# A change to a kernel

A Trainium2 kernel in Tile for eight cores. Each change is traced through the code before it is run; then its result is given, and at the end why.

## The inputs

From the reference program:

~~~python
D_MODEL = 1024
BATCH = 1
SEQ = 128
DEPTH = 2
DEC_BATCH = 1
DEC_SEQ = 1024
PAST_LEN = 256
GRID_W = 64
N_MIXERS = 2
N_GLA_LAYERS = (DEPTH + N_MIXERS - 1) // N_MIXERS
N_FNET_LAYERS = DEPTH // N_MIXERS
GLA_HEADS = 4
GLA_QK = D_MODEL // 2
GLA_V = D_MODEL
GLA_DK = GLA_QK // GLA_HEADS
GLA_DV = GLA_V // GLA_HEADS
GATE_RANK = 16
GATE_TAU = 16.0
CHUNK = 64
GLA_IN = 2 * GLA_QK + 2 * GLA_V + 2 * GATE_RANK
FNET_GROUPS = 4
FNET_GW = D_MODEL // FNET_GROUPS
FFN_DIM = 2816
CONV_W = 3
EPS = 1e-6
kernel_name = "hybrid_gla_fnet_diffusion_step"
_drawn_inputs = setup_float32
def setup_float32(seed: int = 0) -> dict:
    key = jax.random.key(0)
    ks = jax.random.split(key, 24)
    f32 = jnp.float32
    nrm = lambda k, shape, s: jax.random.normal(k, shape, f32) * s
    D = D_MODEL
    return {
        'x_prompt': nrm(ks[0], (BATCH, SEQ, D), 1.0),
        'x_sample': nrm(ks[1], (DEC_BATCH, DEC_SEQ, D), 1.0),
        'state_gla': nrm(ks[2], (DEC_BATCH, N_GLA_LAYERS, 2, GLA_HEADS, GLA_DK, GLA_DV), 0.5),
        'c': nrm(ks[3], (DEC_BATCH, D), 1.0),
        'c_ctx': nrm(ks[4], (D,), 1.0),
        'norm_mix_g': 1.0 + nrm(ks[5], (DEPTH, D), 0.02),
        'norm_ffn_g': 1.0 + nrm(ks[6], (DEPTH, D), 0.02),
        'w_mod': nrm(ks[7], (DEPTH, D, 6 * D), 0.5 * D ** -0.5),
        'b_mod': nrm(ks[8], (DEPTH, 6 * D), 0.02),
        'gla_w_in': nrm(ks[9], (N_GLA_LAYERS, D, GLA_IN), D ** -0.5),
        'gla_w_g2': nrm(ks[10], (N_GLA_LAYERS, 2, GATE_RANK, GLA_QK), GATE_RANK ** -0.5),
        'gla_b_g': nrm(ks[11], (N_GLA_LAYERS, 2, GLA_QK), 0.1),
        'gla_norm_g': 1.0 + nrm(ks[12], (N_GLA_LAYERS, GLA_DV), 0.02),
        'gla_w_o': nrm(ks[13], (N_GLA_LAYERS, GLA_V, D), GLA_V ** -0.5),
        'fnet_w_in': nrm(ks[14], (N_FNET_LAYERS, D, D), D ** -0.5),
        'fnet_w_o': nrm(ks[15], (N_FNET_LAYERS, D, D), D ** -0.5),
        'ffn_w_up': nrm(ks[16], (DEPTH, D, 2 * FFN_DIM), D ** -0.5),
        'ffn_conv_w': nrm(ks[17], (DEPTH, CONV_W, FFN_DIM), CONV_W ** -0.5),
        'ffn_conv_b': nrm(ks[18], (DEPTH, FFN_DIM), 0.02),
        'ffn_w_down': nrm(ks[19], (DEPTH, FFN_DIM, D), FFN_DIM ** -0.5),
        'final_norm_g': 1.0 + nrm(ks[20], (D,), 0.02),
    }
def setup_float32(seed=0):
    import zlib
    import numpy as np
    out = dict(_drawn_inputs(seed))
    spreads = {}
    factors = {'state_gla': 8.0,
     'norm_ffn_g': 7.225,
     'gla_norm_g': 8.0,
     'ffn_conv_b': 8.0,
     'final_norm_g': 2.946}
    for name, (base, spread) in spreads.items():
        noise = np.random.default_rng([zlib.crc32(name.encode()), seed]).standard_normal(out[name].shape)
        drawn = base * np.exp(spread * noise) if base else spread * noise
        out[name] = __import__('jax').numpy.asarray(drawn.astype(out[name].dtype))
    for name, factor in factors.items():
        out[name] = (out[name] * factor).astype(out[name].dtype)
    return out
def setup_inputs():
    return {k: jnp.asarray(v).astype(jnp.bfloat16) for k, v in setup_float32(0).items()}
~~~

## The kernel

This version passes the check below. Parts that the changes do not touch are left out, as marked.

~~~python
import numpy as np
import ml_dtypes
from concourse import bass, mybir
BF = mybir.dt.bfloat16
F32 = mybir.dt.float32
OP = mybir.AluOpType
AF = mybir.ActivationFunctionType
AX = mybir.AxisListType
ALL = [list(range(8))]
C8 = ("core_a", "core_b", "hbm")
T = 144
FB = [(0, 128), (128, 128), (256, 96)]
def input_shard_spec():
    return {
        "x_prompt": (None, C8, None),
        "x_sample": (None, C8, None),
        "state_gla": (None, None, None, ("core_a", "core_b"), None, "hbm"),
        "c": (None, C8),
        "c_ctx": (C8,),
        "w_mod": (None, C8, None),
        "ffn_conv_w": (None, None, C8),
        "ffn_conv_b": (None, C8),
        "ffn_w_down": (None, C8, None),
    }
def _tables():
# ... lines 26 to 31 left out
    sb = ((p[:, None] >= np.arange(16)[None, :]) & (p[:, None] < 16)).astype(np.float64)
# ... lines 33 to 45 left out
    for par in range(2):
        a2 = 2 * np.pi * ((t[:, None] * (2 * m + par)[None, :]) % 1024) / 1024
        for cs, fn in enumerate((np.cos, np.sin)):
            v = (fn(a2) / 32).reshape(4, 128, 8, 2, 32).transpose(1, 0, 3, 2, 4).reshape(128, 4, 2, 256)
            big[:, :, :, par, cs, :] = v
    return small.astype(ml_dtypes.bfloat16), big.reshape(128, 8192).astype(ml_dtypes.bfloat16)
def kernel(tc, ins, outs):
    nc = tc.nc
    V, S, P, G = nc.vector, nc.scalar, nc.tensor, nc.gpsimd
    ET = mybir.EngineType
    small_np, big_np = _tables()
    small_d = nc.inline_tensor(small_np)
    big_d = nc.inline_tensor(big_np)
    pid = nc.partition_id()
    SYNC = mybir.DependencyInfo(mybir.DependencyClass.Sync, mybir.DependencyReason.DATA)
    with tc.sbuf_pool(name="sb", bufs=1) as sp, tc.psum_pool(name="ps", bufs=8) as pp, \
            tc.manual_schedule(engines={ET.PE, ET.Activation, ET.DVE, ET.SP}):
        def sb(shape, dt=BF, name=None, tag=None, bufs=1):
            return sp.tile(shape, dt, name=name, tag=tag or name, bufs=bufs)
        def ps(dt=F32):
            return pp.tile([128, 512 if dt == F32 else 1024], dt, name="ps", tag="ps")
        def ld(out, in_, eng=None, after=None):
            i = (eng or nc.sync).dma_start(out=out, in_=in_)
            if after is not None:
                tc.add_manual_dep(i.ins, after.ins.name, SYNC)
            return i
        chain = []
        st = {}
        def ldc(out, in_, n=3):
            i = ld(out, in_, after=chain[-n] if len(chain) >= n else None)
            chain.append(i)
            return i
        def coll(dst, src, pat, kind):
            with tc.collective(replica_groups=ALL, shared_outs=[dst], sems=1) as cc:
                (recv,) = cc.sems
                inc = cc.remote_dma_broadcast_einops(dst, src, remote_sem=recv, **{kind: pat})
                cc.wait_inc(recv, inc, acquire=[dst])
        def coll_n(dsts, srcs, kw):
            with tc.collective(replica_groups=ALL, shared_outs=list(dsts), sems=len(dsts)) as cc:
                inc = [cc.remote_dma_broadcast_einops(d, s_, remote_sem=m, **kw) for d, s_, m in zip(dsts, srcs, cc.sems)]
                for d, n, m in zip(dsts, inc, cc.sems):
                    cc.wait_inc(m, n, acquire=[d])
        A2A = {"rearrange": "R p S f -> S p R f"}
        AGP = {"repeat": "R p f -> S p R f"}
        def a2a(dst, src):
            coll(dst, src, "R p S f -> S p R f", "rearrange")
        def ag(dst, src):
            coll(dst, src, "R p f -> S p R f", "repeat")
        def warm(n):
            if n <= 0:
                return
            p = ps()
            for _ in range(n):
                P.matmul(p[:, 0:512], cst[:, 128:256], cst[:, 0:512], start=True, stop=True)
        def TT(o, a, b, op):
            return V.tensor_tensor(o, a, b, op)
        NLE = "natural_log_exp_and_others"
        SIL = "silu_and_others"
        cst = sb([128, small_np.shape[1]], BF, "cst")
        xl = sb([128, 1024], BF, "xl", tag="act", bufs=3)
        xc = sb([16, 1024], BF, "xc", tag="og")
        craw = sb([128, 2], BF, "craw")
        vrows = sb([128, 128], BF, "vrows")
        vrows2 = sb([10, 128], BF, "vrows2")
        cwr = sb([8, 352], BF, "cwr", tag="tmp")
        wm0 = sb([128, 6144], BF, "wm0")
        wqk = sb([128, 8, 1056], BF, "wqk")
        wv = sb([128, 8, 1024], BF, "wv")
        wr = sb([128, 8, 1024], BF, "wr")
        wo = sb([128, 8, 1024], BF, "wo")
        w2 = sb([33, 1024], BF, "w2", tag="A")
        s0 = sb([128, 2, 128], BF, "s0")
        epst = sb([128, 1], F32, "epst")
        V.memset(epst[:], 1e-6)
        V.memset(w2[:], 0.0)
        G1 = sb([128, 5632], BF, "G1", tag="wu")
        vct = sb([128, 1024], BF, "vct")
        ksct = G1[:, 3200:4224].rearrange("p (a t) -> p a t", a=8)
# ... lines 124 to 129 left out
        ld(craw[:, 0:1], ins["c"][0].rearrange("(p a) -> p a", a=1), nc.scalar)
        S.preload_act_table_set(SIL)
        ld(craw[:, 1:2], ins["c_ctx"][:].rearrange("(p a) -> p a", a=1))
        ld(wm0[:, 0:2048], ins["w_mod"][0, :, 0:2048])
# ... lines 134 to 153 left out
        S.activation(sc[:], craw[:], AF.Silu)
        S.preload_act_table_set(NLE)
        MOD = sb([128, 96, 2], F32, "MOD")
        BM = sb([128, 128], F32, "BM")
# ... lines 158 to 160 left out
        def mods_part(b0, b1, w, cs):
            p = ps()
            for b in range(b0, b1):
                P.matmul(p[:, (b - b0) * 2:(b - b0) * 2 + 2], w[:, (b % 48) * 128 - cs:(b % 48) * 128 + 128 - cs], sc[:], start=True, stop=True)
            return V.tensor_copy(mp[:, b0:b1, :].rearrange("p a b -> p (a b)"), p[:, 0:(b1 - b0) * 2])
        def mods_ag(b0, b1):
            n = (b1 - b0) * 2
            ag(mall[:, :, 0:n], mp[:, b0:b1, :].rearrange("p a b -> p (a b)"))
        def mods_sum(b0, b1):
            n = (b1 - b0) * 2
            mv = MOD[:, b0:b1, :].rearrange("p a b -> p (a b)")
            V.tensor_reduce(mv, mall[:, :, 0:n].rearrange("p r f -> p f r"), AX.X, OP.add)
            TT(MOD[:, b0:b1, :], MOD[:, b0:b1, :], BM[:, b0:b1].unsqueeze(2).to_broadcast([128, b1 - b0, 2]), OP.add)
# ... lines 174 to 213 left out
        def rstd_of(sqv, w, out, n=1024.0):
            p = ps()
            for k in range(8):
                P.matmul(p[:, 0:w], ones, sqv[:, k, :], start=(k == 0), stop=(k == 7))
            S.activation(out, p[:, 0:w], AF.Ln, bias=epst[:], scale=1.0 / n)
            S.activation(out, out, AF.Exp, scale=-0.5)
        def gain(l, j, goff):
            g = sb([128, 8, 2], F32, f"G{l}{j}")
            b0 = l * 48 + (j + 1) * 8
            V.scalar_tensor_tensor(g[:], MOD[:, b0:b0 + 8, :], 1.0, BM[:, goff:goff + 8].unsqueeze(2).to_broadcast([128, 8, 2]), OP.add, OP.mult)
            b1 = l * 48 + j * 8
            return g, MOD[:, b1:b1 + 8, :]
        g, bb = gain(0, 0, 96)
        hT = sb([128, 8, T], BF, "h")
# ... lines 228 to 232 left out
        TT(hT[:, :, 128:144], hct[:], bb[:, :, 1:2].to_broadcast([128, 8, 16]), OP.add)
        def proj(w, c0, rhs, nb, evict, group=2, wd=T):
            for b in range(0, nb, group):
                p = ps()
                for i in range(group):
                    for k in range(8):
                        P.matmul(p[:, i * wd:(i + 1) * wd], w[:, k, c0 + (b + i) * 128:c0 + (b + i + 1) * 128], rhs(k), start=(k == 0), stop=(k == 7))
                evict(b, p)
        p = ps()
# ... lines 242 to 251 left out
        gm = sb([128, 8 * T], F32, "gm", tag="xg")
        gl_ = sb([128, 8 * T], F32, "gl_", tag="yrA")
        PP = sb([128, 2, 4 * T + 1], F32, "PP", tag="u")
        V.memset(PP[:, 0, 0:1], 0.0)
        V.memset(PP[:, 1, 0:1], 0.0)
        for z in range(2):
            for i0 in (0, 2):
                p = ps()
                for i in range(2):
                    s = z * 4 + i0 + i
                    P.matmul(p[:, i * T:(i + 1) * T], w2[:, s * 128:(s + 1) * 128], glr[:], start=True, stop=True)
                c0, c1 = (z * 4 + i0) * T, (z * 4 + i0 + 2) * T
                S.activation(gl_[:, c0:c1], p[:, 0:2 * T], AF.Abs)
# ... lines 265 to 271 left out
        KS = G1[:, 1152:2176].rearrange("p (a t) -> p a t", a=8)
        kst = G1[:, 2176:3200].rearrange("p (a t) -> p a t", a=8)
        El = G1[:, 4224:5248].rearrange("p (a t) -> p a t", a=8)
        KSC = G1[:, 5248:5376].rearrange("p (a t) -> p a t", a=8)
        hk = lambda k: hT[:, k, :]
        f2 = lambda ap: ap.rearrange("p a t -> p (a t)")
        proj(wqk, 512, hk, 4, lambda b, p: S.copy(f2(qk[:, 4 + b:6 + b, :]), p[:, 0:2 * T]))
        DD1 = sb([128, 2, 8, 128], F32, "DD1", tag="HA")
        DD2 = sb([128, 2, 8, 128], F32, "DD2", tag="HB")
# ... lines 281 to 284 left out
        EAB = sb([128, 4, 8, 128], BF, "EAB", tag="yrB")
# ... lines 286 to 289 left out
        QS = sb([128, 8, 128], BF, "QS", tag="act", bufs=3)
        W3 = sb([128, 3072], BF, "W3", tag="wd")
        QD, KD, XL = (W3[:, i * 1024:(i + 1) * 1024].rearrange("p (a t) -> p a t", a=8) for i in range(3))
        QC = sb([128, 8, 16], BF, "QC")
        KDC = sb([128, 8, 16], BF, "KDC")
        r16 = 1.0 / 16
        PSz = [PP[:, z, 0:576].rearrange("p (s t) -> p s t", t=T) for z in range(2)]
        PIz = [PP[:, z, 1:577].rearrange("p (s t) -> p s t", t=T) for z in range(2)]
        bc = lambda ap, n: ap.to_broadcast([128, 4, n])
        zsl = [slice(0, 4), slice(4, 8)]
        ql, kl = qk[:, 0:4, 0:128], qk[:, 4:8, 0:128]
        qc, kc = qk[:, 0:4, 128:144], qk[:, 4:8, 128:144]
        M_ = lambda o, a, b: TT(o, a, b, OP.mult)
        vt = sb([128, 1024], BF, "vt", tag="act", bufs=3)
        def vproj(b):
            p = ps()
            for i in range(2):
                for k in range(8):
                    P.matmul(p[:, i * T:(i + 1) * T], wv[:, k, (b + i) * 128:(b + i + 1) * 128], hT[:, k, :], start=(k == 0), stop=(k == 7))
            S.copy(f2(vT[:, b:2 + b, :]), p[:, 0:2 * T])
        def GD(z):
            zs, X, PS_, PI_ = zsl[z], (PIz if z == 0 else PSz)[z], PSz[z], PIz[z]
            GT = lambda o, a, b: G.tensor_tensor(o, a, b, OP.subtract)
            for i in range(2):
                GT(Dd[:, zs, 64 * i:64 * i + 64], X[:, :, 64 * i:64 * i + 64], bc(PI_[:, :, 64 * i + 31:64 * i + 32], 64))
            GT(Dl[:, zs, :], X[:, :, 0:128], bc(PI_[:, :, 63:64], 128))
            if z == 1:
                GT(D2[:, zs, :], X[:, :, 0:128], bc(PI_[:, :, 127:128], 128))
                GT(Dc2[:, zs, :], X[:, :, 128:144], bc(PI_[:, :, 143:144], 16))
            else:
                GT(D1[:, zs, :], X[:, :, 0:128], bc(PS_[:, :, 0:1], 128))
                GT(Dc1[:, zs, :], X[:, :, 128:144], bc(PS_[:, :, 128:129], 16))
        for z in range(2):
            zs, X, PS_, PI_ = zsl[z], (PIz if z == 0 else PSz)[z], PSz[z], PIz[z]
            zc = slice(z * 4 * T, (z + 1) * 4 * T)
            V.tensor_tensor_scan(PP[:, z, 1:577], gm[:, zc], gl_[:, zc], 0.0, OP.add, OP.subtract)
            if z == 0:
# ... lines 327 to 333 left out
                vproj(4)
            else:
                TT(D1[:, zs, :], X[:, :, 0:128], bc(PS_[:, :, 0:1], 128), OP.subtract)
                TT(Dc1[:, zs, :], X[:, :, 128:144], bc(PS_[:, :, 128:129], 16), OP.subtract)
# ... lines 338 to 352 left out
        for b in range(8):
            P.transpose(pv[:, b * 128:(b + 1) * 128], vT[:, b, 0:128], ident)
        S.copy(vt[:, 0:512], pv[:, 0:512])
        S.copy(vt[:, 512:1024], pv[:, 512:1024])
        S.activation(dec[:], dec[:], AF.Exp, scale=r16)
        pkc = ps(BF)
# ... lines 359 to 361 left out
        for b in range(8):
            P.transpose(pvc[0:16, b * 128:(b + 1) * 128], vT[:, b, 128:144], ident)
        Us2 = sb([128, 2, 8, 130], F32, "Us2", tag="ysA")
        Ur2 = sb([128, 2, 8, 130], F32, "Ur2", tag="ysB")
        UsL32, UsC32, UrL32, UrC32 = Us2[:, 0], Us2[:, 1], Ur2[:, 0], Ur2[:, 1]
# ... lines 367 to 370 left out
        for h in range(4):
            p = ps()
            for z in range(2):
                P.matmul(p[:, z * 256:(z + 1) * 256], kst[:, 4 * z + h, :], vt[:, h * 256:(h + 1) * 256], start=True, stop=True)
            o = UsL[:, 2 * h:2 * h + 2, 0:256].rearrange("p a (z d) -> p z a d", z=2)
            i = p[:].rearrange("p (z a d) -> p z a d", z=2, a=2)
            ev = (S.copy if h % 2 == 0 else V.tensor_copy)(o, i)
        a2a(UrL32, UsL32)
        ld(wm0[:, 2048:5120], ins["w_mod"][0, :, 2048:5120], after=ev)
        ld(wo[:, :, 0:256], wov[:, :, 0:256])
# ... lines 381 to 383 left out
        V.tensor_scalar(Dc2[:, 4:8, :], Dc2[:, 4:8, :], 1280.0, None, OP.min)
        S.copy(f2(ksct[0:16]), pkc[0:16, :])
        S.copy(vct[0:16, :], pvc[0:16, :])
        S.copy(xT[:, :, 0:128], px[:].rearrange("p (k t) -> p k t", k=8))
# ... lines 388 to 390 left out
        RS = sb([128, 8, T], BF, "RS")
        proj(wr, 0, hk, 8, lambda b, p: rsb.append(p))
        S.activation(Ep, Dd, AF.Exp, scale=r16)
        S.activation(Em, Dd, AF.Exp, scale=-r16)
# ... lines 395 to 406 left out
        def chain_step(ch, c, eng=V):
            src, dst, u = (c, c + 1, c) if ch % 2 == 0 else (8 - c, 7 - c, 7 - c)
            eng.scalar_tensor_tensor(Sh[ch][:, dst, :], Sh[ch][:, src, :], dcv[ch // 2][:, u, ch % 2:ch % 2 + 1], (UrL, UrC)[ch // 2][:, u, (ch % 2) * 128:(ch % 2) * 128 + 128], OP.mult, OP.add)
# ... lines 410 to 412 left out
        for n in (3, 2, 2):
# ... lines 414 to 419 left out
            c0 += n
        a2a(Sall[:, 0], SsL)
        S.activation(E1[:, 0:4, :], D1[:, 0:4, :], AF.Exp, scale=r16)
        S.activation(E2[:, 4:8, :], D2[:, 4:8, :], AF.Exp, scale=-r16)
# ... lines 424 to 434 left out
        def ctx_chain(c0, c1):
            for c in range(c0, c1):
                for ch in range(2, 4):
                    chain_step(ch, c)
            st["cc"] = V.tensor_copy(SsC[:, c0:c1, 0:128], Sh[2][:, c0:c1, :])
            V.tensor_copy(SsC[:, 8 - c1:8 - c0, 128:256], Sh[3][:, 9 - c1:9 - c0, :])
        A = sb([128, 8, 128], BF, "A")
# ... lines 442 to 444 left out
        for z in range(2):
            p = ps()
            for h in range(4):
                s = 4 * z + h
                P.matmul(p[:, h * 128:(h + 1) * 128], KD[:, s, :], QD[:, s, :], start=True, stop=True)
            for h in range(4):
                s = 4 * z + h
                P.matmul(p1[:, s * 64:(s + 1) * 64], XL[:, s, :], XL[:, s, 64:128] if z == 0 else XL[:, s, 0:64], start=True, stop=True)
            evA = TT(A[:, 4 * z:4 * z + 4, :], p[:].rearrange("p (h t) -> p h t", h=4), mask[z].unsqueeze(1).to_broadcast([128, 4, 128]), OP.mult)
        ld(wo[:, :, 512:768], wov[:, :, 512:768], after=evA)
        ld(wo[:, :, 768:1024], wov[:, :, 768:1024])
        p1v = p1[:].rearrange("p (s t) -> p s t", s=8)
        S.copy(A[0:64, 0:4, 64:128], p1v[0:64, 0:4])
        V.tensor_copy(A[64:128, 4:8, 0:64], p1v[64:128, 4:8])
        warm(5)
        S.preload_act_table_set(SIL)
        for i in range(4):
            S.activation(f2(RS[:, 2 * i:2 * i + 2, :]), rsb[i][:, 0:2 * T], AF.Silu)
        M_(QS[:, z0, :], ql, E1[:, z0, :])
        evq = M_(QS[:, z1, :], ql, E2[:, z1, :])
        def ctx_prep():
            M_(QC[:, z0, :], qc, Ec1[:, z0, :])
            M_(QC[:, z1, :], qc, Ec2[:, z1, :])
            M_(KDC[:, z0, :], kc, Ecd[:, z0, :])
            M_(KDC[:, z1, :], kc, Ecd[:, z1, :])
        def ctx_qk():
            p = ps()
            for s in range(8):
                P.matmul(p[0:16, s * 16:(s + 1) * 16], KDC[:, s, :], QC[:, s, :], start=True, stop=True)
            for z in range(2):
                TT(Ac[0:16, 4 * z:4 * z + 4, :], p[0:16, 64 * z:64 * z + 64].rearrange("p (h t) -> p h t", h=4), mask16[z][0:16].unsqueeze(1).to_broadcast([16, 4, 16]), OP.mult)
# ... lines 476 to 487 left out
        HALF = ((0, 64), (64, 80), (64, 64), (128, 16), (64, 40), (104, 40))
        PARTS = (((0, 64, 0),), ((0, 64, 0), (64, 80, 1)), ((0, 64, 0),), ((0, 16, 1),), ((0, 40, 0),), ((0, 24, 0), (24, 40, 1)))
        orstd = sb([128, 4, T], F32, "orstd")
        def o_mm(gr):
            c0, w = HALF[gr]
            p = ps()
            vv, AA, qq, ss, cc = (vct, Ac, QC, SaC, 0) if gr == 3 else (vt, A, QS, SaL, c0)
            for blk in range(8):
                h = blk // 2
                o = p[:, blk * w:(blk + 1) * w]
                for z in range(2):
                    P.matmul(o, vv[:, blk * 128:(blk + 1) * 128], AA[:, 4 * z + h, cc:cc + w], start=(z == 0), stop=False)
                for z in range(2):
                    P.matmul(o, ss[:, blk, z * 128:(z + 1) * 128], qq[:, 4 * z + h, cc:cc + w], start=False, stop=(z == 1))
            pv = p[:, 0:8 * w].rearrange("p (b t) -> p b t", b=8)
            return pv
        def o_sq(gr, pv):
            c0, w = HALF[gr]
            S.activation(osq[:, :, c0:c0 + w], pv, AF.Square)
        def o_norm(gr):
            c0, w = HALF[gr]
            p = ps()
            for h in range(4):
                for a in range(2):
                    P.matmul(p[:, h * w:(h + 1) * w], ones, osq[:, 2 * h + a, c0:c0 + w], start=(a == 0), stop=(a == 1))
            rv = orstd[:, :, c0:c0 + w]
            S.activation(rv, p[:, 0:4 * w].rearrange("p (h t) -> p h t", h=4), AF.Ln, bias=epst[:], scale=1.0 / 256)
            S.activation(rv, rv, AF.Exp, scale=-0.5)
        def o_mul(gr, pv):
            c0, w = HALF[gr]
            ot = sb([128, 8, 80], F32, "ot", tag="tmp")
            for a in range(2):
                TT(ot[:, a:8:2, 0:w], pv[:, a:8:2, :], orstd[:, :, c0:c0 + w], OP.mult)
            TT(og[:, :, c0:c0 + w], ot[:, :, 0:w], RS[:, :, c0:c0 + w], OP.mult)
        def gadd(hf, d0, nd, pv, l, j, vsq=False):
            c0, w = HALF[hf]
            tmp = sb([128, 8, 80], F32, "tmp")
            gt = MOD[:, l * 48 + j * 8 + d0:l * 48 + j * 8 + d0 + nd, :]
            for a, b, g in PARTS[hf]:
                TT(tmp[:, 0:nd, a:b], pv[:, :, a:b], gt[:, :, g:g + 1].to_broadcast([128, nd, b - a]), OP.mult)
            xv = xT[:, d0:d0 + nd, c0:c0 + w]
            st["ev"] = TT(xv, tmp[:, 0:nd, 0:w], xv, OP.add)
            if vsq:
                TT(sq[:, d0:d0 + nd, c0:c0 + w], xv, xv, OP.mult)
            else:
                S.activation(sq[:, d0:d0 + nd, c0:c0 + w], xv, AF.Square)
        def proj_half(hf, w_, src, evict, part=None):
            c0, w = HALF[hf]
            nd = 8 if w <= 40 else 4
            for d0 in (range(0, 8, nd) if part is None else (4 * part,) if nd == 4 else (0,) if part == 0 else ()):
                p = ps()
                for i in range(nd):
                    for k in range(8):
                        P.matmul(p[:, i * w:(i + 1) * w], w_[:, k, (d0 + i) * 128:(d0 + i + 1) * 128], src[:, k, c0:c0 + w] if src.shape[2] == T else src[:, k, :], start=(k == 0), stop=(k == 7))
                evict(d0, nd, p[:, 0:nd * w].rearrange("p (d t) -> p d t", d=nd))
        def norm_half(hf, gb, dst, w0=4, w1=0, mid=None):
# ... lines 544 to 555 left out
            for a, b, q in PARTS[hf]:
                st["hC"] = TT(dst[:, :, a:b], xgv[:, :, a:b], bb[:, :, q:q + 1].to_broadcast([128, 8, b - a]), OP.add)
        def hhalf(hf):
            return sb([128, 8, HALF[hf][1]], BF, f"h{'AB'[hf]}", tag=("vct", "hB")[hf])
        def ffn_in(hf, gb, w0, w1):
            hh = hhalf(hf)
            norm_half(hf, gb, hh, w0, w1)
            w = HALF[hf][1]
            H = sb([128, 8, 8 * w], BF, f"H{'AB'[hf]}", tag=f"H{'AB'[hf]}")
            ag(H[:], f2(hh[:]))
            return H[:].rearrange("p r (k t) -> p r k t", k=8)
        def load_up(l, after=None):
            wu = sb([128, 8, 2, 352], BF, f"wu{l}", tag="wu")
            src = ins["ffn_w_up"][l].rearrange("(k p) n -> p k n", p=128)
            ld(wu[:, :, 0, :], src[:, :, bass.ds(pid * 352, 352)], after=after)
            ld(wu[:, :, 1, :], src[:, :, bass.ds(pid * 352 + 2816, 352)])
            return wu
        def load_down(l):
            wd = sb([128, 3, 1024], BF, f"wd{l}", tag="wd")
            ld(wd[:, 0:2, :], ins["ffn_w_down"][l, 0:256].rearrange("(b p) n -> p b n", p=128))
            ld(wd[0:96, 2, :], ins["ffn_w_down"][l, 256:352, :])
            return wd
        wu0 = load_up(0, evq)
        h0 = sb([128, 1152], BF, "h0", tag="h")
        HB0 = sb([128, 5120], BF, "HB0", tag="HB")
        HA0 = sb([128, 4096], BF, "HA0", tag="HA")
        Hs = {0: HA0[:], 2: HB0[:, 0:4096], 3: HB0[:, 4096:5120]}
        hs = {0: h0[:, 0:512], 2: h0[:, 512:1024], 3: h0[:, 1024:1152]}
        Hk = {g: Hs[g].rearrange("p (r k t) -> p r k t", r=8, k=8) for g in Hs}
        hv = {g: hs[g].rearrange("p (k t) -> p k t", k=8) for g in hs}
        def ffn0_ag(g):
            ag(Hs[g].rearrange("p (r f) -> p r f", r=8), hs[g])
        def uc_mm():
            for h in range(4):
                p = ps()
                for z in range(2):
                    P.matmul(p[:, z * 256:(z + 1) * 256], ksct[:, 4 * z + h, :], vct[:, h * 256:(h + 1) * 256], start=True, stop=True)
                pu.append(p)
        pu = []
        pvA = o_mm(0)
        o_sq(0, pvA)
        S.preload_act_table_set(NLE)
        uc_mm()
        o_norm(0)
# ... lines 600 to 605 left out
        for h in range(4):
            o = UsC[:, 2 * h:2 * h + 2, 0:256].rearrange("p a (z d) -> p z a d", z=2)
            S.copy(o, pu[h][:].rearrange("p (z a d) -> p z a d", z=2, a=2))
        a2a(UrC32, UsC32)
        ld(wm0[:, 5120:6144], ins["w_mod"][0, :, 5120:6144])
        warm(1)
# ... lines 612 to 617 left out
        gb0 = gain(0, 3, 112)
        ga = lambda g: lambda d0, nd, pv: gadd(g, d0, nd, pv, 0, 2)
        proj_half(0, wo, og, ga(0))
        norm_half(0, gb0, hv[0], 0, 4, lambda: o_mul(2, pvB))
        ffn0_ag(0)
        V.memset(Sh[2][:, 0, :], 0.0)
# ... lines 624 to 626 left out
        fov = ins["fnet_w_o"][0].rearrange("(k p) n -> p k n", p=128)
        ld(fo[:, :, 0:512], fov[:, :, 0:512], after=st["cc"])
        proj_half(2, wo, og, ga(2))
        norm_half(2, gb0, hv[2], 5, 2, lambda: ctx_chain(2, 4))
        ffn0_ag(2)
        ctx_chain(4, 8)
        ctx_prep()
        a2a(Sall[:, 1], SsC)
        S.copy(fin[:, 0:128], Sh[2][:, 8, :])
        S.copy(fin[:, 128:256], Sh[3][:, 0, :])
        gate = []
        epst2 = ssq[:, 0:1]
        def cwb(l, b):
            n = FB[b][1]
            return [BM2[0:n, 10 + b * 8 + l * 3 + t:11 + b * 8 + l * 3 + t] for t in range(3)] + [BM2[0:n, 16 + b * 8 + l:17 + b * 8 + l]]
        def up_mm(wu, b, w, rhs, out):
            o, n = FB[b]
            for k in range(8):
                P.matmul(out[0:n], wu[:, k, w, o:o + n], rhs(k), start=(k == 0), stop=(k == 7))
        def conv_lat(l, b, p):
            n = FB[b][1]
            w0, w1, w2_, cb_ = cwb(l, b)
            act = sb([128, 8, 64], F32, "act", tag="act", bufs=3)
            src = p[0:n, :].rearrange("p (r t) -> p r t", t=64)
            dst = act[0:n]
            st["cv"] = S.activation(dst, src, AF.Identity, bias=cb_, scale=w1)
            V.scalar_tensor_tensor(dst[:, :, 1:64], src[:, :, 0:63], w0, dst[:, :, 1:64], OP.mult, OP.add)
            V.scalar_tensor_tensor(dst[:, :, 0:63], src[:, :, 1:64], w2_, dst[:, :, 0:63], OP.mult, OP.add)
            return act
        def fin_lat(b, act, pg, u):
            n = FB[b][1]
            sa = sb([128, 8, 64], BF, "sa", bufs=2)
            S.activation(sa[0:n], act[0:n], AF.Silu)
            TT(u[0:n, b, :, 0:64], sa[0:n], pg[0:n, :].rearrange("p (r t) -> p r t", t=64), OP.mult)
        def up_lat(l, wu, H, u, bs=(0, 1, 2)):
            for b in bs:
                pa, pg = ps(), ps()
                up_mm(wu, b, 0, lambda k: H[:, :, k, 0:64], pa)
                up_mm(wu, b, 1, lambda k: H[:, :, k, 0:64], pg)
                fin_lat(b, conv_lat(l, b, pa), pg, u)
        def up_ctx(l, wu, H):
            bk = []
            cb = sb([128, 3, 130], F32, "cb", tag="act", bufs=3)
            actc = sb([128, 3, 128], F32, "actc", tag="act", bufs=3)
            V.memset(cb[:, :, 0:130:129], 0.0)
            for b in range(3):
                n = FB[b][1]
                w0, w1, w2_, cb_ = cwb(l, b)
                p = ps()
                for w in range(2):
                    up_mm(wu, b, w, lambda k: H[:, :, k, :], p[:, w * 128:(w + 1) * 128])
                bk.append(p)
                S.copy(cb[0:n, b, 1:129], p[0:n, 0:128])
                S.activation(actc[0:n, b], cb[0:n, b, 1:129], AF.Identity, bias=cb_, scale=w1)
            return bk, actc, cb
        def conv_ctx(l, actc, cb):
            for b in range(3):
                n = FB[b][1]
                w0, w1, w2_, cb_ = cwb(l, b)
                ac, c = actc[0:n, b], cb[0:n, b]
                V.scalar_tensor_tensor(ac, c[:, 0:128], w0, ac, OP.mult, OP.add)
                V.scalar_tensor_tensor(ac, c[:, 2:130], w2_, ac, OP.mult, OP.add)
        def fin_ctx(bk, actc, u):
            sac = sb([128, 3, 128], BF, "sac", tag="sa", bufs=2)
            S.activation(sac[:, 0:2], actc[:, 0:2], AF.Silu)
            S.activation(sac[0:96, 2], actc[0:96, 2], AF.Silu)
            for b in range(3):
                n = FB[b][1]
                TT(u[0:n, b, :, 64:80], sac[0:n, b].rearrange("p (r t) -> p r t", t=16), bk[b][0:n, 128:256].rearrange("p (r t) -> p r t", t=16), OP.mult)
        def down_d(wd, uv, d, dst, e):
            w = uv.shape[3]
            p = ps()
            for b, (o, n) in enumerate(FB):
                P.matmul(p[:, 0:8 * w], wd[0:n, b, d * 128:(d + 1) * 128], uv[0:n, b], start=(b == 0), stop=(b == 2))
            e(dst, p[:, 0:8 * w].rearrange("p (r t) -> p r t", t=w))
        def sum_pe(gr, yr, l):
            w = HALF[gr][1]
            p = ps()
            for r in range(8):
                P.matmul(p[:, 0:8 * w], ident, yr[:, r, :], start=(r == 0), stop=(r == 7))
            gadd(gr, 0, 8, p[:, 0:8 * w].rearrange("p (d t) -> p d t", d=8), l, 5)
        def sum_tree(yr, d0, l):
            t2 = sb([128, 2, 256], F32, "t2", tag="act", bufs=3)
            TT(yr[:, 0:4], yr[:, 0:4], yr[:, 4:8], OP.add)
            TT(t2[:], yr[:, 0:2], yr[:, 2:4], OP.add)
            TT(t2[:, 0], t2[:, 0], t2[:, 1], OP.add)
            gadd(0, d0, 4, t2[:, 0].rearrange("p (d t) -> p d t", d=4), l, 5, True)
        def new_u():
            U = sb([128, 3456], BF, "u", tag="u")
            return U[:, 0:1536].rearrange("p (b r t) -> p b r t", b=3, r=8), U[:, 1536:3456].rearrange("p (b r t) -> p b r t", b=3, r=8)
        def ffn(l, wu, wd, uA, uB, HC, pre_sum, norm):
            bk, actc, cb = up_ctx(l, wu, HC)
            pre_sum()
            YSA = sb([128, 2, 8, 256], BF, "YSA", tag="ysA")
            YRA = sb([128, 2, 8, 256], BF, "YRA", tag="yrA")
            YSB = sb([128, 2, 8, 320], BF, "YSB", tag="ysB")
            YRB = sb([128, 2, 8, 320], BF, "YRB", tag="yrB")
            for d in range(8):
                down_d(wd, uA, d, YSA[:, d // 4, :, (d % 4) * 64:(d % 4) * 64 + 64], S.copy if d % 2 else V.tensor_copy)
                if d == 0:
                    conv_ctx(l, actc, cb)
                if d == 1:
                    fin_ctx(bk, actc, uB)
                if d % 4 == 3:
                    a2a(YRA[:, d // 4], YSA[:, d // 4])
            S.preload_act_table_set(NLE)
            for d in range(16):
                g = d // 8
                down_d(wd, uB[:, :, :, 40 * g:40 * g + 40], d % 8, YSB[:, g, :, (d % 8) * 40:(d % 8) * 40 + 40], S.copy)
                if d % 8 == 7:
                    a2a(YRB[:, g], YSB[:, g])
                if d == 1:
                    sum_tree(YRA[:, 0], 0, l)
                if d == 6:
                    sum_tree(YRA[:, 1], 4, l)
            r0 = norm(0)
            sum_pe(4, YRB[:, 0], l)
            r0(0)
            st["evB"] = st["ev"]
            if l == 0:
                load_tab()
            r4 = norm(4)
            sum_pe(5, YRB[:, 1], l)
            r0(1)
            r5 = norm(5)
            r4(0)
            r4(1)
            r5(0)
            r5(1)
        fw = sb([128, 8, 1024], BF, "fw", tag="wqk")
        wm1 = sb([128, 6144], BF, "wm1", tag="wr")
        fall = sb([128, 8, 256], BF, "fall", tag="yrB")
        def mid_up0():
            ld(wm1[:], ins["w_mod"][1], after=st["cv"])
            ld(fw[:], ins["fnet_w_in"][0].rearrange("(k p) n -> p k n", p=128))
        def mid_up1():
            st["wd"] = load_down(0)
            state_out()
            ld(fo[:, :, 512:1024], fov[:, :, 512:1024], after=st["hC"])
        def load_tab():
            tab = sb([128, 4, 2, 2, 2, 256], BF, "tab", tag="wo")
            st["tab"] = tab
            tv = tab[:].rearrange("p a b c d e -> p (a b c d e)")
            for i in range(2):
                ld(tv[:, 4096 * i:4096 * i + 4096], big_d[:, 4096 * i:4096 * i + 4096], after=st["evB"] if i == 0 else None)
            ld(cst[:, 544:1824], small_d[:, 544:1824])
        def state_out():
            for z in range(2):
                for h in range(4):
                    ld(outs[2][0, 0, z, h].rearrange("k (a d) -> k a d", a=2), fall[:, 2 * h:2 * h + 2, z * 128:(z + 1) * 128])
        def mid_down0():
            mods_part(40, 48, wm0, 0)
            mods_part(48, 96, wm1, 0)
            mods_ag(40, 96)
        def pre_sum0():
            mods_sum(40, 96)
            st["gb"] = gain(1, 0, 104)
            st["gb2"] = gain(1, 3, 120)
        ur = []
        ub = {}
        def fnet_norm(g):
            if g == 0:
                hh = hhalf(0)
                ub[0] = sb([128, 8, 104], BF, "us0", tag="h")
                ur.append(sb([128, 8, T], BF, "ur", tag="og"))
            elif g == 4:
                st["h45"] = sb([128, 2, 8, 40], BF, "h45", tag="hB")
                hh = st["h45"][:, 0]
            else:
                hh = st["h45"][:, 1]
            norm_half(g, st["gb"], hh, 0, 3 if g == 5 else 0)
            def rest(part):
                if g == 5 and part == 0:
                    ub[5] = sb([128, 8, 40], BF, "us5", tag="orstd")
                u_ = ub[5][:] if g == 5 else ub[0][:, :, HALF[g][0]:HALF[g][0] + HALF[g][1]]
                proj_half(g, fw, hh, lambda d0, nd, pv: S.copy(u_[:, d0:d0 + nd, :], pv), part)
                if part == 0:
                    return
                if g == 4:
                    a2a(ur[0][:, :, 0:104], ub[0][:])
                if g == 5:
                    warm(7)
                    a2a(ur[0][:, :, 104:144], u_)
            return rest
        uA, uB = new_u()
        Ha = lambda k: Hk[0][:, :, k, :]
        pg, ac = [], []
        def upa(b, w):
            p = ps()
            up_mm(wu0, b, w, Ha, p)
            if w:
                pg.append(p)
            else:
                ac.append(conv_lat(0, b, p))
        upa(0, 0)
        upa(0, 1)
        ag(fall[:], fin[:])
        upa(1, 0)
        mid_up0()
        ctx_qk()
        upa(1, 1)
        upa(2, 0)
        pvC = o_mm(3)
        o_sq(3, pvC)
        upa(2, 1)
        o_norm(3)
        o_mul(3, pvC)
        pa, pgb = ps(), ps()
        up_mm(wu0, 0, 0, lambda k: Hk[2][:, :, k, :], pa)
        proj_half(3, wo, og, ga(3))
        up_mm(wu0, 0, 1, lambda k: Hk[2][:, :, k, :], pgb)
        norm_half(3, gb0, hv[3], 0)
        ffn0_ag(3)
        mid_up1()
        mid_down0()
        S.preload_act_table_set(SIL)
        for b in range(3):
            fin_lat(b, ac[b], pg[b], uA)
        fin_lat(0, conv_lat(0, 0, pa), pgb, uB)
        up_lat(0, wu0, Hk[2], uB, (1,))
        up_lat(0, wu0, Hk[2], uB, (2,))
        ffn(0, wu0, st["wd"], uA, uB, Hk[3], pre_sum0, fnet_norm)
        ur, tab = ur[0], st["tab"]
        uc = sb([128, 128], BF, "uc", tag="QC")
        V.tensor_copy(uc[:].rearrange("p (r t) -> p r t", t=16), ur[:, :, 128:144])
        nid = sb([128, 128], BF, "nid", tag="Ec1")
        V.tensor_scalar(nid[:], ident, -1.0, None, OP.mult)
        uab = sb([128, 2, 512], BF, "uab", tag="A")
        uct = sb([128, 128], BF, "uct", tag="KDC")
        for sg, mt in enumerate((ident, nid[:])):
            p = ps()
            for r in range(4):
                P.matmul(p[:, r * 128:(r + 1) * 128], ur[:, r, 0:128], ident, start=True, stop=False)
                P.matmul(p[:, r * 128:(r + 1) * 128], ur[:, 4 + r, 0:128], mt, start=False, stop=True)
            (V.tensor_copy if sg else S.copy)(uab[:, sg, :], p[:])
        pt2 = ps(BF)
        P.transpose(pt2[:, 0:128], uc[:], ident)
        warm(2)
        VS0 = sb([128, 8, 2, 64], BF, "VS0", tag="ysA")
        VS1 = sb([128, 8, 2, 80], BF, "VS1", tag="ysB")
        VR0 = sb([128, 8, 2, 64], BF, "VR0", tag="yrA")
        VR1 = sb([128, 8, 2, 80], BF, "VR1", tag="yrB")
        f3 = lambda ap: ap.rearrange("p r a t -> p r (a t)")
        for hf, VS, VR in ((0, VS0, VR0), (1, VS1, VR1)):
            for cs_ in range(2):
                p = ps()
                for par in range(2):
                    for t in range(4):
                        P.matmul(p[:, par * 256:par * 256 + 256], uab[:, par, t * 128:(t + 1) * 128], tab[:, t, hf, par, cs_, :], start=(t == 0), stop=(t == 3))
                ev = (V.tensor_copy if cs_ else S.copy)(VS[:, :, cs_, 0:64].rearrange("p r (j a) -> p a r j", a=2), p[:].rearrange("p (a r j) -> p a r j", a=2, r=8))
            a2a(f3(VR[:]), f3(VS[:]))
            if hf == 0:
                S.copy(uct[:], pt2[:, 0:128])
                for cs_ in range(2):
                    p = ps()
                    P.matmul(p[:, 0:128], uct[:], (cxT, sxT)[cs_], start=True, stop=True)
                    V.tensor_copy(VS1[:, :, cs_, 64:80], p[:, 0:128].rearrange("p (r t) -> p r t", t=16))
        fT = sb([128, 8, T], BF, "fT", tag="RS")
        def chdft(hf, VR):
            c0, w = HALF[hf]
            for g0 in ((0,) if hf == 0 else (0, 2)):
                ng = 4 if hf == 0 else 2
                p = ps()
                for gi in range(ng):
                    for o in range(2):
                        n = 0
                        for tb, cs_ in ((ccT, 0), (scT, 1)):
                            for c in range(2):
                                P.matmul(p[:, (gi * 2 + o) * w:(gi * 2 + o + 1) * w], tb[:, c, o * 128:(o + 1) * 128], VR[:, 2 * (g0 + gi) + c, cs_, :], start=(n == 0), stop=(n == 3))
                                n += 1
                pv = p[:, 0:2 * ng * w].rearrange("p (b t) -> p b t", t=w)
                S.copy(fT[:, 2 * g0:2 * g0 + 2 * ng, c0:c0 + w], pv)
        wu1 = load_up(1, ev)
        wd1 = load_down(1)
        warm(4)
        chdft(0, VR0)
        proj_half(0, fo, fT, lambda d0, nd, pv: gadd(0, d0, nd, pv, 1, 2))
        chdft(1, VR1)
        HA1 = ffn_in(0, st["gb2"], 0, 0)
        proj_half(1, fo, fT, lambda d0, nd, pv: gadd(1, d0, nd, pv, 1, 2))
        HB1 = ffn_in(1, st["gb2"], 4, 2)
        S.preload_act_table_set(SIL)
        def final(hf):
            c0, w = HALF[hf]
            if hf == 0:
                yT = hhalf(0)
            elif hf == 4:
                st["h45"] = sb([128, 2, 8, 40], BF, "y45", tag="hB")
                yT = st["h45"][:, 0]
            else:
                yT = st["h45"][:, 1]
            xgv = xg2[:, :, c0:c0 + w]
            TT(xgv, xT[:, :, c0:c0 + w], BM2[:, 0:8].unsqueeze(2).to_broadcast([128, 8, w]), OP.mult)
            rs = sb([128, T], F32, "rstd", bufs=2)
            rstd_of(sq[:, :, c0:c0 + w], w, rs[:, 0:w])
            TT(yT[:, :, :], xgv, rs[:, 0:w].unsqueeze(1).to_broadcast([128, 8, w]), OP.mult)
            yl = sb([64, 2, 512], BF, f"yl{hf}", tag={0: "og", 4: "RS", 5: "h"}[hf])
            ya = sb([w, 2, 8, 512], BF, f"ya{hf}", tag={0: "wv", 4: "wqk", 5: "wr"}[hf])
            def rest(part):
                if part:
                    return
                for i in range(2):
                    pt = ps(BF)
                    for k in range(4):
                        P.transpose(pt[0:w, k * 128:(k + 1) * 128], yT[:, 4 * i + k, :], ident)
                    (V.tensor_copy if i else S.copy)(yl[0:w, i], pt[0:w, 0:512])
                coll_n([ya[:, i] for i in range(2)], [yl[0:w, i] for i in range(2)], AGP)
                nl = 24 if hf == 5 else w
                for i in range(2):
                    ov = outs[1][0].rearrange("(r p) d -> p r d", p=128)
                    ld(ov[c0:c0 + nl, :, 512 * i:512 * i + 512], ya[0:nl, i])
                    if hf == 5:
                        ld(outs[0][0].rearrange("(r p) d -> p r d", p=16)[:, :, 512 * i:512 * i + 512], ya[24:40, i])
            return rest
        uA1, uB1 = new_u()
        up_lat(1, wu1, HA1, uA1)
        up_lat(1, wu1, HB1, uB1)
        ffn(1, wu1, wd1, uA1, uB1, HB1[:, :, :, 64:80], lambda: None, final)
~~~

## The check

Each version is built for the chip and then run in the instruction-level simulator with its race detector on. The run must end, and the outputs must be finite and agree with the reference within bounds. A version can fail by a data race, a semaphore race, a deadlock, NaN or inf, wrong values, a read of memory that it has not written, or a refusal by the build. The simulator fills memory that was never written with NaN and refuses most reads of bytes that still belong to an earlier tile. Tile gives a tile its slot at its first write; tiles of one tag take their slots in the order in which the code first writes them, while other ready work may be reordered; a deadlock over slots is found when the kernel is built. The race detector takes semaphore waits and drains, with what follows from them, as order. Queue order serves between TensorE's matmuls and transposes, except in the row-tile case below; on another engine it does not order a compute instruction's write after an earlier compute instruction's read, whatever the distance. It also counts as data races, when nothing orders them, two engines on one PSUM bank and 32-partition quadrant, reads included; two matmuls from different row tiles of one tiling mode into one bank and quadrant; and two Pool instructions in which different Q7 cores both read or both write the same 16 partitions, the cores being counted from each operand's start partition. A wait on an engine's compute instruction covers its earlier compute instructions. Most reads of SBUF or PSUM bytes last written under another tensor's name are refused, padding included.

## Change 1, to the kernel above

~~~diff
--- before.py
+++ after.py
@@ -82,7 +82,7 @@
                 cc.wait_inc(recv, inc, acquire=[dst])
         def coll_n(dsts, srcs, kw):
             with tc.collective(replica_groups=ALL, shared_outs=list(dsts), sems=len(dsts)) as cc:
-                inc = [cc.remote_dma_broadcast_einops(d, s_, remote_sem=m, **kw) for d, s_, m in zip(dsts, srcs, cc.sems)]
+                inc = [cc.remote_dma_broadcast_einops(d, s_, remote_sem=m, **k) for d, s_, m, k in zip(dsts, srcs, cc.sems, kw)]
                 for d, n, m in zip(dsts, inc, cc.sems):
                     cc.wait_inc(m, n, acquire=[d])
         A2A = {"rearrange": "R p S f -> S p R f"}
@@ -714,40 +714,42 @@
         def new_u():
             U = sb([128, 3456], BF, "u", tag="u")
             return U[:, 0:1536].rearrange("p (b r t) -> p b r t", b=3, r=8), U[:, 1536:3456].rearrange("p (b r t) -> p b r t", b=3, r=8)
-        def ffn(l, wu, wd, uA, uB, HC, pre_sum, norm):
-            bk, actc, cb = up_ctx(l, wu, HC)
-            pre_sum()
+        def down_A(wd, uA):
             YSA = sb([128, 2, 8, 256], BF, "YSA", tag="ysA")
             YRA = sb([128, 2, 8, 256], BF, "YRA", tag="yrA")
+            for d in range(8):
+                down_d(wd, uA, d, YSA[:, d // 4, :, (d % 4) * 64:(d % 4) * 64 + 64], V.tensor_copy if d % 4 == 1 else S.copy)
+                if d % 4 == 3:
+                    a2a(YRA[:, d // 4], YSA[:, d // 4])
+            return YRA
+        def ffn(l, wu, wd, YRA, uB, HC, norm):
+            bk, actc, cb = up_ctx(l, wu, HC)
             YSB = sb([128, 2, 8, 320], BF, "YSB", tag="ysB")
             YRB = sb([128, 2, 8, 320], BF, "YRB", tag="yrB")
-            for d in range(8):
-                down_d(wd, uA, d, YSA[:, d // 4, :, (d % 4) * 64:(d % 4) * 64 + 64], S.copy if d % 2 else V.tensor_copy)
+            for d in range(16):
+                g = d // 8
+                down_d(wd, uB[:, :, :, 40 * g:40 * g + 40], d % 8, YSB[:, g, :, (d % 8) * 40:(d % 8) * 40 + 40], S.copy)
                 if d == 0:
                     conv_ctx(l, actc, cb)
                 if d == 1:
                     fin_ctx(bk, actc, uB)
-                if d % 4 == 3:
-                    a2a(YRA[:, d // 4], YSA[:, d // 4])
-            S.preload_act_table_set(NLE)
-            for d in range(16):
-                g = d // 8
-                down_d(wd, uB[:, :, :, 40 * g:40 * g + 40], d % 8, YSB[:, g, :, (d % 8) * 40:(d % 8) * 40 + 40], S.copy)
-                if d % 8 == 7:
-                    a2a(YRB[:, g], YSB[:, g])
-                if d == 1:
-                    sum_tree(YRA[:, 0], 0, l)
-                if d == 6:
+                    S.preload_act_table_set(NLE)
                     sum_tree(YRA[:, 1], 4, l)
-            r0 = norm(0)
+                if d == 7:
+                    a2a(YRB[:, 0], YSB[:, 0])
+                if d == 11:
+                    r0 = norm(0)
+            tail = norm(-1, YRB[:, 1], YSB[:, 1])
+            if not tail:
+                a2a(YRB[:, 1], YSB[:, 1])
+            r0(0)
+            r0(1)
             sum_pe(4, YRB[:, 0], l)
-            r0(0)
             st["evB"] = st["ev"]
             if l == 0:
                 load_tab()
             r4 = norm(4)
             sum_pe(5, YRB[:, 1], l)
-            r0(1)
             r5 = norm(5)
             r4(0)
             r4(1)
@@ -784,7 +786,9 @@
             st["gb2"] = gain(1, 3, 120)
         ur = []
         ub = {}
-        def fnet_norm(g):
+        def fnet_norm(g, *a):
+            if g < 0:
+                return False
             if g == 0:
                 hh = hhalf(0)
                 ub[0] = sb([128, 8, 104], BF, "us0", tag="h")
@@ -844,8 +848,11 @@
             fin_lat(b, ac[b], pg[b], uA)
         fin_lat(0, conv_lat(0, 0, pa), pgb, uB)
         up_lat(0, wu0, Hk[2], uB, (1,))
+        YRA0 = down_A(st["wd"], uA)
         up_lat(0, wu0, Hk[2], uB, (2,))
-        ffn(0, wu0, st["wd"], uA, uB, Hk[3], pre_sum0, fnet_norm)
+        pre_sum0()
+        sum_tree(YRA0[:, 0], 0, 0)
+        ffn(0, wu0, st["wd"], YRA0, uB, Hk[3], fnet_norm)
         ur, tab = ur[0], st["tab"]
         uc = sb([128, 128], BF, "uc", tag="QC")
         V.tensor_copy(uc[:].rearrange("p (r t) -> p r t", t=16), ur[:, :, 128:144])
@@ -906,7 +913,10 @@
         proj_half(1, fo, fT, lambda d0, nd, pv: gadd(1, d0, nd, pv, 1, 2))
         HB1 = ffn_in(1, st["gb2"], 4, 2)
         S.preload_act_table_set(SIL)
-        def final(hf):
+        def final(hf, *a):
+            if hf < 0:
+                st["tailB"] = a
+                return True
             c0, w = HALF[hf]
             if hf == 0:
                 yT = hhalf(0)
@@ -930,7 +940,10 @@
                     for k in range(4):
                         P.transpose(pt[0:w, k * 128:(k + 1) * 128], yT[:, 4 * i + k, :], ident)
                     (V.tensor_copy if i else S.copy)(yl[0:w, i], pt[0:w, 0:512])
-                coll_n([ya[:, i] for i in range(2)], [yl[0:w, i] for i in range(2)], AGP)
+                if hf == 0:
+                    coll_n([st["tailB"][0]] + [ya[:, i] for i in range(2)], [st["tailB"][1]] + [yl[0:w, i] for i in range(2)], [A2A, AGP, AGP])
+                else:
+                    coll_n([ya[:, i] for i in range(2)], [yl[0:w, i] for i in range(2)], [AGP, AGP])
                 nl = 24 if hf == 5 else w
                 for i in range(2):
                     ov = outs[1][0].rearrange("(r p) d -> p r d", p=128)
@@ -940,5 +953,9 @@
             return rest
         uA1, uB1 = new_u()
         up_lat(1, wu1, HA1, uA1)
-        up_lat(1, wu1, HB1, uB1)
-        ffn(1, wu1, wd1, uA1, uB1, HB1[:, :, :, 64:80], lambda: None, final)
+        up_lat(1, wu1, HB1, uB1, (0,))
+        YRA1 = down_A(wd1, uA1)
+        up_lat(1, wu1, HB1, uB1, (1,))
+        sum_tree(YRA1[:, 0], 0, 1)
+        up_lat(1, wu1, HB1, uB1, (2,))
+        ffn(1, wu1, wd1, YRA1, uB1, HB1[:, :, :, 64:80], final)
~~~

### Trace

**Step 1. Hunks in order.**
- `coll_n`: `**kw` becomes one pattern dict per entry, through `zip(dsts, srcs, cc.sems, kw)`.
- `down_A` splits YSA/YRA (tags `ysA`, `yrA`) and their two `a2a` calls out of `ffn`; evictions go to DVE for d = 1, 5 and otherwise to ACT.
- `ffn`: receives YRA; `conv_ctx`, `fin_ctx`, the NLE preload and the second `sum_tree` move into the 16-trip loop; `norm(0)` runs at d = 11; `r0(0)`, `r0(1)` run before `sum_pe(4)`; the second YRB exchange depends on `tail`.
- `fnet_norm`: returns False for g < 0.
- Layer 0 call site: `down_A`, `pre_sum0`, first `sum_tree` ahead of `ffn`.
- `final`: g < 0 stores `st["tailB"]` and returns True; hf = 0 sends three exchanges in one collective.
- Layer 1 call site: `up_lat` split around `down_A` and `sum_tree`.

**Step 2. `coll_n` arguments.** Do list lengths agree, or does `zip` drop one? At hf = 0, dsts are YRB half, ya 0, ya 1; srcs are YSB half, yl 0, yl 1; kw is `[A2A, AGP, AGP]`; `sems=len(dsts)` is 3. At hf = 4 and 5 every list has 2 entries. The comprehension's `k` is local to it. The YRB pair is `[128, 8, 320]` to `[128, 8, 320]` under `R p S f -> S p R f`, the pattern `a2a` already passes to `coll`. The ya pairs are `[64, 512]` to `[64, 8, 512]`. Each destination has its own semaphore, so no wait can be met by another entry's increment; each is acquired by name. `A2A` had no printed user before; any call of `coll_n` in left-out lines cannot be judged.

**Step 3. Is YRB[:, 1] delivered before it is read?** Layer 0: `norm(-1, ...)` gives False, so `a2a(YRB[:, 1], YSB[:, 1])` runs right after trip 15, whose eviction fills columns 280 to 320 of YSB half 1. Layer 1: `tail` is True, and `r0(0)` calls `coll_n` with the stored pair. `sum_pe(5, YRB[:, 1], l)` follows `r0(0)` in both layers, and `acquire=[d]` orders the receipt before that read. `st["tailB"]` is set before `r0(0)` reads it. `r0` is bound at d = 11, before use.

**Step 4. uA and uB inputs.** Does `down_A` read u before it is written? Layer 0: the `fin_lat(b, ac[b], pg[b], uA)` loop fills blocks 0, 1, 2 earlier. Layer 1: `up_lat(1, wu1, HA1, uA1)` does. wd comes from `mid_up1` or `load_down(1)`, both earlier. For the 16-trip loop, g = 0 reads columns 0:40, written by `fin_lat` as `0:64`, with the `(2,)` block done before `ffn`. In trip 0, trip 1 and middle trip 7 `down_d` reads no context column. Trip 8 is the first to read 40:80, and `fin_ctx` wrote 64:80 at d = 1. Block 2 uses only 96 rows on both sides. No unwritten byte appears here.

**Step 5. MOD for the early sum.** `gadd(0, d0, 4, ..., l, 5, True)` reads MOD 40:44 at layer 0. Could it precede the summation? `pre_sum0()` stands on the line above `sum_tree(YRA0[:, 0], 0, 0)` and runs `mods_sum(40, 96)`. Layer 1 needs 88:92, covered by the same call. Its gains are also ready before `fnet_norm` uses `st["gb"]`.

**Step 6. In-place tree beside the second exchange.** `TT(yr[:, 0:4], yr[:, 0:4], yr[:, 4:8], OP.add)` writes YRA half 0 while half 1 may still arrive. The halves are disjoint 4096-byte ranges. Half 0 was acquired by its own collective, and nobody sends into it again. The second tree at d = 1 takes half 1 after its own acquire. Both stay on DVE, with Tile supplying the waits.

**Step 7. norm(0) at d = 11.** It needs xT and sq for columns 0:64 in all 8 blocks. Blocks 0:4 come from the tree before `ffn`, 4:8 from the tree at d = 1; both pass `vsq=True`, so DVE writes sq. `sum_pe(4)` later touches columns 64:104 only. Part of `norm_half` is left out; its visible signature takes hf = 0 unchanged. In `final`, `rstd_of(sq[:, :, c0:c0 + w]...)` reads those same 64 columns. This closes on the two tree calls.

**Step 8. ACT table.** Can Ln or Silu meet the wrong set? The last Silu is in `fin_ctx` at d = 1; the NLE preload follows directly; Ln and Exp first come at d = 11. The copies between are Copy, which the Trainium skill's ScalarE page lists as filler in every set. `up_ctx` uses Identity, filler as well, before that.

**Step 9. Slots.** Tag `act`, 3 buffers: layer 1 runs act for block 1, t2, act for block 2, then cb, actc, then t2 at d = 1. Each act is last read by its own `fin_lat`; cb and actc are last read at d = 0 and 1, before the second t2 is written. PSUM: the three `bk` banks are held through d = 0 and d = 1, so at most five are needed around them, of 8. A wait cycle needs DVE blocked on YRA while its sender needs this DVE later: the sends rely on YSA evictions at d = 1 and 5, earlier on DVE than the tree. That ordering admits no cycle.

**Step 10. Reused tags.** `ysA`/`yrA` in layer 1 held VS0 and VR0; VR0 is last read in `chdft(0, VR0)`, before `down_A`. Tag `vct` held the layer's previous hA or vct, whose readers precede `norm(0)`. Tag `h` held h0, sent by `ffn0_ag(3)` earlier. `yrB` held fall; `state_out` precedes it. Tag `og` for yl0 held ur, last read before the transforms. Sizes do not grow.

**Step 11. r0(1) moved early.** In `fnet_norm`, `r0(0)` and `r0(1)` write us0 columns 0:64 in two groups of four; `a2a(ur[0][:, :, 0:104], ub[0][:])` fires only in `r4(1)`, after columns 64:104 are filled by `r4(0)` and `r4(1)`. `st["evB"]` is taken right after `sum_pe(4)`, whose `gadd` sets `st["ev"]`. In `final`, `r0(1)` returns at `if part`.

**Step 12. Engines.** The new DVE and ACT evictions read PSUM and write bf16 SBUF, legal for both; the collectives use SBUF only. The exclusive-bank rule of the Trainium skill's PSUM page is respected, as each bank has one evicting engine after its matmuls.

**Step 13. Weighing.** No fault was reached. The riskiest new access is `sum_pe(5, YRB[:, 1], l)` in layer 1, whose data now arrive in a collective with two gathers of another shape; `cc.wait_inc(m, n, acquire=[d])` per destination closes it. What remains open is unseen `coll_n` callers and the builder's view of three mixed patterns. The forecast is a pass.

Verdict before the run: it passes the check (chance of passing: 85 in 100).

### Result

The version passed the check.

## Why change 1 passed

A near version read memory that it had not written, or went out of bounds:

~~~text
concourse.bass_interp.WorkerFailure: Worker process crashed during simulation: 3 (exit code 1), 5 (exit code 1), 6 (exit code 1), 7 (exit code 1)
Worker 3 raised RuntimeError: Attempt to read data for sbuf tensor MOD_152 (id: 25) accessed memory that's uninitialized
(The other workers' errors are in this exception's `raised`, and on stderr.)
~~~

From that version to this one:

~~~diff
--- before.py
+++ after.py
@@ -723,7 +723,6 @@
                     a2a(YRA[:, d // 4], YSA[:, d // 4])
             return YRA
-        def ffn(l, wu, wd, YRA, uB, HC, pre_sum, norm):
+        def ffn(l, wu, wd, YRA, uB, HC, norm):
             bk, actc, cb = up_ctx(l, wu, HC)
-            pre_sum()
             YSB = sb([128, 2, 8, 320], BF, "YSB", tag="ysB")
             YRB = sb([128, 2, 8, 320], BF, "YRB", tag="yrB")
@@ -852,6 +851,7 @@
         YRA0 = down_A(st["wd"], uA)
         up_lat(0, wu0, Hk[2], uB, (2,))
+        pre_sum0()
         sum_tree(YRA0[:, 0], 0, 0)
-        ffn(0, wu0, st["wd"], YRA0, uB, Hk[3], pre_sum0, fnet_norm)
+        ffn(0, wu0, st["wd"], YRA0, uB, Hk[3], fnet_norm)
         ur, tab = ur[0], st["tab"]
         uc = sb([128, 128], BF, "uc", tag="QC")
@@ -959,3 +959,3 @@
         sum_tree(YRA1[:, 0], 0, 1)
         up_lat(1, wu1, HB1, uB1, (2,))
-        ffn(1, wu1, wd1, YRA1, uB1, HB1[:, :, :, 64:80], lambda: None, final)
+        ffn(1, wu1, wd1, YRA1, uB1, HB1[:, :, :, 64:80], final)
~~~

The most fragile place is the early `sum_tree(YRA0[:, 0], 0, 0)`. It calls `gadd(0, d0, 4, ..., l, 5, True)`, which reads the gate `MOD[:, 40:44, :]`. The printed writer of that range is `mods_sum(40, 96)`, inside `pre_sum0`. Here `pre_sum0()` stands on the line above, so `MOD` is written first and Tile orders the read after it.

The near version called `pre_sum()` only inside `ffn`, after `up_ctx`, while the tree already stood before the call. The tree was then traced ahead of the write, and no dependency could repair that. Its message, a read of `MOD_152` that is "uninitialized", fits the moved call, the only functional difference between the two. The message does not name the reader, but between the tree and `pre_sum()` only `up_ctx` is traced, and it reads no `MOD`, so the reader is the tree's `gadd`.

The kernel before the change was safe because `pre_sum()` ran at the head of `ffn` and its first tree came later, at `d == 1` of the 16-trip loop. The deciding rule, a read must follow its write in code order, comes from the code and the message.

The other risk, `YRB[:, 1]` in layer 1, holds. Its exchange is traced in `r0(0)` with `acquire=[d]`, before `sum_pe(5, YRB[:, 1], l)`, and each destination has its own semaphore.

On a chip. No chip run of this version is shown, and a pass in the simulator leaves that open.

The trace in hindsight. The forecast was right. Step 5 decided it: `MOD` 40:44 is written by `pre_sum0()` one line earlier, and 88:92 by the same call. Step 3 closed the merged collective.

Step 1 is false: "the second `sum_tree` move into the 16-trip loop". It was already in that loop, at `d == 6`, and moved to `d == 1`.

Step 11 is false: "filled by `r4(0)` and `r4(1)`". For group 4, w = 40 gives nd = 8, so `r4(0)` fills all eight blocks and `r4(1)` iterates over `()` before starting the exchange.

Step 12 is too broad in "each bank has one evicting engine". It holds for the banks of `down_d`, but the `bk` banks are read by ACT in `up_ctx` and later by DVE in `fin_ctx`, and there it is Tile's ordering that keeps the two engines apart.

Steps 7 and 8 rest partly on the left-out `norm_half`. The run settles the doubt about mixed patterns in one `coll_n` in the simulator.

To carry over. When a consumer is hoisted out of a function, check that the call producing its other operands, here the gate in `MOD`, is hoisted above it as well, since code order decides what Tile can order.
